# A change to a kernel

A Trainium2 kernel in raw Bass. Each change is traced through the code before it is run; then its result is given, and at the end why.

## The inputs

From the reference program:

~~~python
D_MODEL = 1024
BATCH = 1
SEQ = 4096
DEPTH = 1
N_MIXERS = 2
GRID_W = 64
N_FOURIER_GROUPS = 4
FOURIER_GROUP_DIM = D_MODEL // N_FOURIER_GROUPS
N_HEADS = 16
HEAD_DIM = D_MODEL // N_HEADS
WIN_ROWS = 8
WIN_COLS = 16
N_EXPERTS = 32
N_GROUPS = 4
EXPERTS_PER_GROUP = N_EXPERTS // N_GROUPS
TOP_K = 2
D_EXPERT = D_MODEL // 2
ROUTE_BLOCK = 256
DEEPNORM_ALPHA = (2 * DEPTH) ** 0.25
DEEPNORM_BETA = (8 * DEPTH) ** -0.25
LN_EPS = 1e-5
N_FOURIER_LAYERS = (DEPTH + N_MIXERS - 1) // N_MIXERS
N_NA_LAYERS = DEPTH // N_MIXERS
kernel_name = 'hybrid_fnet_natten_grouped_moe_deepnorm'
_drawn_inputs = setup_inputs
def setup_inputs(seed: int = 0) -> dict:
    key = jax.random.key(seed)
    ks = jax.random.split(key, 14)
    f32 = jnp.float32
    def nrm(k, shape, scale):
        return jax.random.normal(k, shape, f32) * scale
    d_inv = D_MODEL ** -0.5
    return {
        'x': nrm(ks[0], (BATCH, SEQ, D_MODEL), 1.0),
        'fourier_w_in': nrm(ks[1], (N_FOURIER_LAYERS, D_MODEL, D_MODEL), d_inv),
        'fourier_w_out': nrm(ks[2], (N_FOURIER_LAYERS, D_MODEL, D_MODEL), d_inv * DEEPNORM_BETA),
        'na_w_qkv': nrm(ks[3], (N_NA_LAYERS, D_MODEL, 3 * D_MODEL), d_inv),
        'na_rpb': nrm(ks[4], (N_NA_LAYERS, N_HEADS, 2 * WIN_ROWS - 1, 2 * WIN_COLS - 1), 0.02),
        'na_w_out': nrm(ks[5], (N_NA_LAYERS, D_MODEL, D_MODEL), d_inv * DEEPNORM_BETA),
        'router_w': nrm(ks[6], (D_MODEL, N_EXPERTS), d_inv),
        'router_b': nrm(ks[7], (N_EXPERTS,), 0.01),
        'expert_w_gate': nrm(ks[8], (DEPTH, N_EXPERTS, D_MODEL, D_EXPERT), d_inv),
        'expert_w_up': nrm(ks[9], (DEPTH, N_EXPERTS, D_MODEL, D_EXPERT), d_inv),
        'expert_w_down': nrm(ks[10], (DEPTH, N_EXPERTS, D_EXPERT, D_MODEL), D_EXPERT ** -0.5 * DEEPNORM_BETA),
        'ln_g': 1.0 + nrm(ks[11], (DEPTH, 2, D_MODEL), 0.02),
        'ln_b': nrm(ks[12], (DEPTH, 2, D_MODEL), 0.02),
    }
def setup_inputs(seed=0):
    import zlib
    import numpy as np
    out = dict(_drawn_inputs(seed))
    spreads = {}
    factors = {}
    for name, (base, spread) in spreads.items():
        noise = np.random.default_rng([zlib.crc32(name.encode()), seed]).standard_normal(out[name].shape)
        drawn = base * np.exp(spread * noise) if base else spread * noise
        out[name] = __import__('jax').numpy.asarray(drawn.astype(out[name].dtype))
    for name, factor in factors.items():
        out[name] = (out[name] * factor).astype(out[name].dtype)
    return out
~~~

## The kernel

This version passes the check below. Parts that the changes do not touch are left out, as marked.

~~~python
from contextlib import ExitStack
import numpy as np
import concourse.bass as bass
from concourse import mybir
P = 128
S, D = 4096, 1024
N2 = S // P
GROUP_DIM = 256
NG = D // GROUP_DIM
CH = D // P
HALF = 512
E, EG, EPG = 32, 4, 8
F = 512
FC = F // P
PAIRS = P // 2
# ... lines 16 to 21 stand in the diff
FB = 4
ARENA = 16512
ALPHA = 2.0 ** 0.25
EPS = 1e-5
F32 = mybir.dt.float32
F32R = mybir.dt.float32r
I32 = mybir.dt.int32
# ... lines 29 to 31 left out
ds = bass.ds
def shape_constants():
# ... lines 34 to 70 left out
    before = (np.arange(P)[:, None] < np.arange(P)[None, :]) * 1.0
# ... lines 72 to 78 left out
    at, cols, off = {}, [], 0
    for name, a in parts:
        a = a.reshape(P, -1)
        at[name] = (off, off + a.shape[1])
# ... lines 83 to 86 left out
def own_wait(eng, sem, value, gate):
    eng.wait_ge(sem, value)
    eng.sem_inc(gate, 1)
PASSES = ((0, 0), (0, 1), (1, 0))
class Steps:
    def __init__(self, eng, sem):
        self.eng, self.sem, self.start, self.k = eng, sem, 0, 0
    def begin(self, start):
        self.start, self.k = start, 0
    def link(self, ins):
        self.k += 1
        ins.then_inc(self.sem, 1)
        self.eng.wait_ge(self.sem, self.start + self.k)
# ... lines 100 to 103 left out
def is_first(g, n=1):
    return isinstance(g, int) and g < n
# ... lines 106 to 109 left out
def tr_base(g):
    if isinstance(g, int) and g >= GROUPS - 1:
        return 8 * g if g == GROUPS - 1 else 8 * (GROUPS - 1) + 4
    return 8 * g + 4
def bcast(v, n):
    return bass.AP(v.tensor, v.offset, [[0, n]] + [list(d) for d in v.ap])
def rep_mid(v, n):
    return bass.AP(v.tensor, v.offset, [list(v.ap[0]), [0, n]] + [list(d) for d in v.ap[1:]])
def rep_last(v, n):
    return bass.AP(v.tensor, v.offset, [list(d) for d in v.ap] + [[0, n]])
def trunk_kernel(nc, x, w_in, w_out, router_w, router_b, w_gate, w_up, w_down, ln_g, ln_b,
# ... lines 121 to 128 stand in the diff
            return t[:, :]
        class Row:
            def __init__(self, kib, end):
                self.byte, self.end = int(kib * 1024), int(end * 1024)
            def take(self, name, cols, dt=F32):
                self.byte, lo = self.byte + (cols * 4 + 31) // 32 * 32, self.byte
                assert self.byte <= self.end, name
                return at(name, lo / 1024, cols, dt)
        def sem(name):
            return ctx.enter_context(nc.semaphore(name))
        A = [at("a_hi", 0, CH * D, F32R), at("a_lo", 32, CH * D, F32R)]
# ... lines 140 to 158 left out
        grow = Row(192, 200)
        rw, m2s = grow.take("rw", CH * E), grow.take("m2s", 2 * 2 * P)
        wgu = [[at(f"wgu{b}_{n}", kib, 2 * CH * F, F32R).rearrange("p (m c f) -> p m c f", m=2, c=CH)
                for n, kib in (("hi", lo), ("lo", lo + 32))] for b, lo in enumerate((0, 128))]
        wd = [at(f"wd_{n}", kib, FC * D, F32R).rearrange("p (c f) -> p c f", c=FC)
              for n, kib in (("hi", 64), ("lo", 80))]
        mxT = [at(f"mxT_{n}", kib, D, F32R).rearrange("p (c n) -> p c n", c=CH)
               for n, kib in (("hi", 96), ("lo", 100))]
        hidT = [at(f"hidT_{n}", kib, F, F32R).rearrange("p (c n) -> p c n", c=FC)
                for n, kib in (("hi", 104), ("lo", 106))]
# ... lines 169 to 194 stand in the diff
                return v.rearrange("p (a b) -> p a b", a=dims[0])
            if len(dims) == 3:
                return v.rearrange("p (a b c) -> p a b c", a=dims[0], b=dims[1])
            return v
        lnst, lnmv = small("lnst", FB, 2, 6), small("lnmv", FB, 2)
        lnstd, lnrs, lnsh = small("lnstd", FB), small("lnrs", FB), small("lnsh", FB)
        sc, sel, sel2, eq, rank, msum = (small(n, 2, E) for n in ("sc", "sel", "sel2", "eq", "rank", "msum"))
        onehot = [small("onehot0", 2, E), small("onehot1", 2, E)]
        top = [small("top0", 2, EG), small("top1", 2, EG)]
# ... lines 204 to 209 stand in the diff
            return cst[:, lo:hi]
        f1, ident, before, ones = (cview(n) for n in ("f1", "ident", "before", "ones"))
        first, firstg, ebase, steps = (cview(n) for n in ("first", "firstg", "ebase", "steps"))
# ... lines 213 to 220 stand in the diff
        w_out_s = w_out_t.rearrange("p (c n) -> p c n", c=CH)
        fold = fold_t.rearrange("p (m c g n) -> p m c g n", m=2, c=CH, g=NG)
# ... lines 223 to 230 left out
        rows = rows_t.rearrange("p (b s d) -> p b s d", b=2, s=2)
        hT = hT_t.rearrange("p (c n) -> p c n", c=CH)
        xrow_s = xrow.rearrange("p (d c) -> p c d", c=CH)
        pairs = [ctx.enter_context(nc.psum_tensor(f"ps{i}", [P, D], F32)) for i in range(4)]
        bank = [pairs[i // 2][:, (i % 2) * HALF:(i % 2 + 1) * HALF] for i in range(8)]
        psP, psQ, psX, psR = pairs
        psG, psY, psX0, psX1 = bank[0], pairs[1], bank[4], bank[5]
        psU = bank[1][:, 0:F // 2], bank[7][:, 0:F // 2]
        psH = bank[6][:, 0:2 * P], bank[0][:, 0:2 * P]
        c_in = sem("c_in")
        rb_in = sem("rb_in")
        wo_in, wi_in = sem("wo_in"), sem("wi_in")
        folded_e, folded_o = sem("folded_e"), sem("folded_o")
        x_in = [sem("x_in0"), sem("x_in1")]
        y1_out = [sem("y1_out0"), sem("y1_out1")]
        job_ps, job_act, job_dve = sem("job_ps"), sem("job_act"), sem("job_dve")
        yt_in = [sem("yt_in0"), sem("yt_in1")]
        rows_in = [sem("rows_in0"), sem("rows_in1")]
        xj_ps, xj_ev = sem("xj_ps"), sem("xj_ev")
        q_ps, p_ps, q_ev, p_ev, q_used = (sem(n) for n in ("q_ps", "p_ps", "q_ev", "p_ev", "q_used"))
# ... lines 251 to 258 stand in the diff
        dve_gate, pool_gate = sem("dve_gate"), sem("pool_gate")
        edge_ok, edge_read, edge_zero = sem("edge_ok"), sem("edge_read"), sem("edge_zero")
        tab_ok = sem("tab_ok")
# ... lines 262 to 268 stand in the diff
            sem(n) for n in ("silu_ok", "hida_ok", "hidb_ok", "h0_ps", "h1_ps", "hh_ev", "hl_ev"))
# ... lines 270 to 277 stand in the diff
        JOB_AB = JOB_S1 + 2 * N2
        AB_JOBS = 4 * CH
        def phase0_dst(j):
            h = slice(j % 2 * HALF, (j % 2 + 1) * HALF)
# ... lines 282 to 287 left out
        def ab_dst(j, part):
            return (A, B)[j // 16][part][:, j % 16 // 2, j % 2 * HALF:(j % 2 + 1) * HALF]
        def s2_src(jj):
            return psX[:, (jj % 2) * HALF:(jj % 2 + 1) * HALF].rearrange(
                "p (c q m n) -> p c q m n", c=2, q=2, m=2)
        def s2_dst(part, m, jj):
            return xt[part][:, m, 2 * jj:2 * jj + 2, :].rearrange("p c (q n) -> p c q n", q=2)
# ... lines 295 to 302 stand in the diff
                tile(lo + 1, 2 * i + b, b, lo, 1, last)
                with eng.If(hi > lo + 2):
                    with eng.Fori(lo + 2, hi) as t:
                        tile(t, 2 * i + b, b, lo, 2, last)
            with eng.Fori(0, E // 2 - 1) as i:
                for b in range(2):
                    expert(i, b)
            expert(E // 2 - 1, 0)
            expert(E // 2 - 1, 1, last=True)
        block = ctx.enter_context(nc.Block())
        @block.sync
        def _(sp):
            for b in range(2):
                sp.sem_inc(y1_out[b], 16)
            sp.dma_start(cst[:, :], consts).then_inc(c_in, 16)
            sp.dma_start(w_out_s, w_out.rearrange("(c p) n -> p c n", p=P)).then_inc(wo_in, 16)
            sp.dma_start(w_in_s, w_in.rearrange("(c p) n -> p c n", p=P)).then_inc(wi_in, 16)
            x_v = x.rearrange("(p n) d -> p n d", n=N2)
            def load_x(i, b):
                sp.dma_start(xch[:, b], x_v[:, ds(4 * i + 2 * b, 2), :]).then_inc(x_in[b], 16)
            load_x(0, 0)
            load_x(0, 1)
# ... lines 325 to 333 stand in the diff
                sp.dma_start(yd[:, ds(4 * i + 2 * b, 2), :], ych[:, b]).then_inc(y1_out[b], 16)
            STEPS = N2 // 4
            with sp.Fori(0, STEPS - 1) as i:
                for b in range(2):
                    sp.wait_ge(job_ps, JOB_S1 + 8 * i + 4 * b + 4)
# ... lines 339 to 342 left out
            for b in range(2):
                sp.wait_ge(y1_out[b], 16 * STEPS + 16)
            def load_yt(g, i, b, first=False):
                if not first:
                    sp.wait_ge(xj_ps, s2_base(g - 2) + 4)
                sp.dma_start(yt[:, b], yd_v[:, ds(2 * g, 2), :]).then_inc(yt_in[b], 16)
                sp.dma_start(m2t[:, b], m2[:, ds(2 * g, 2), :]).then_inc(yt_in[b], 16)
            yd_v = yd.rearrange("(q a) n d -> (a n) q d", a=4)
# ... lines 351 to 357 stand in the diff
            sp.dma_start(rwv, router_w.rearrange("(c p) e -> p c e", p=P)).then_inc(rb_in, 16)
            sp.dma_start(lng[:, :], bcast(ln_g[0], P)).then_inc(ln_in, 16)
            sp.dma_start(lnb[:, :], bcast(ln_b[0], P)).then_inc(ln_in, 16)
# ... lines 361 to 363 left out
            with sp.Fori(1, GROUPS // 2 - 1) as i:
# ... lines 365 to 367 left out
            for b in range(2):
                store_h(GROUPS - 2 + b, b)
# ... lines 370 to 397 stand in the diff
                for b in range(FB):
                    load_fin(FB * i + b, i, b)
        @block.tensor
        def _(pe):
# ... lines 402 to 478 left out
            def second_stage(g, i, b):
                base_j = s2_base(g)
                pe.wait_ge(yt_in[b], 32 * i + 32)
                for jj in range(4):
# ... lines 483 to 488 left out
                    for c in range(2):
                        for q in range(2):
                            lo = (jj % 2) * HALF + c * 256 + q * P
# ... lines 492 to 496 left out
            def product(g, m, ps, w, free, done, edge_row=False):
# ... lines 498 to 511 left out
                mm.then_inc(done, 1)
            def turn_rows(g, b, base_j):
                for s in range(2):
                    pe.wait_ge(h_ok, 2 * g + 1 + s)
                    for hh in range(2):
# ... lines 517 to 520 left out
                        for c in range(4):
                            lo = (jj % 2) * HALF + c * P
# ... lines 523 to 527 left out
                    if s == 0 and not is_first(g):
                        pe.wait_ge(sg_ok, g)
# ... lines 530 to 532 left out
                    mm.then_inc(lg_ps, 1)
            def ranks(g):
                pe.wait_ge(m_ok, g + 1)
# ... lines 536 to 540 left out
                nc.tensor.matmul(r2, ones, msum[:, 1], start=False, stop=True).then_inc(rk_ps, 1)
# ... lines 542 to 566 left out
            pe.sem_inc(x1_ps, 1)
            pe.sem_inc(y1_ps, 1)
            pe.wait_ge(p_ev, GROUPS)
            pe.wait_ge(q_ev, GROUPS)
            pe.wait_ge(xj_ev, tr_base(GROUPS) + 4)
            pe.wait_ge(tab_ok, 1)
            def turn_x(half, done):
# ... lines 574 to 577 left out
                mm.then_inc(done, 1)
            def turn_hidden(half, done):
# ... lines 580 to 582 left out
                mm.then_inc(done, 1)
# ... lines 584 to 590 left out
            def tile(t, e, b, lo, kind, last):
# ... lines 592 to 600 left out
                pe.wait_ge(xrow_in, 16 * t + 32)
                turn_x(0, x0_ps)
                pe.wait_ge(hidb_ok, t + 1)
                turn_hidden(1, h1_ps)
                turn_x(1, x1_ps)
                pe.wait_ge(wlo_ok, PIECES * e + PIECES)
                pe.wait_ge(ya_ok, t + 1)
                pe.wait_ge(yd_ok, t + 1)
                for h in range(2):
                    cols = slice(h * HALF, (h + 1) * HALF)
                    for n, (l, r) in enumerate(PASSES):
                        if h == 0 and n != 1:
                            pe.wait_ge(hh_ev if n == 0 else hl_ev, 2 * t + 2)
                        for c in range(FC):
                            mm = nc.tensor.matmul(psY[:, cols], hidT[l][:, c, :],
                                                  wd[r][:, c, cols],
                                                  start=(n == 0 and c == 0),
                                                  stop=(n == 2 and c == FC - 1))
                    mm.then_inc(y0_ps if h == 0 else y1_ps, 1)
# ... lines 620 to 626 stand in the diff
                act.wait_ge(job_ps, j + 1)
                nc.scalar.copy(dst, src).then_inc(job_act, 1)
# ... lines 629 to 631 left out
            with act.Fori(0, N2 // 4) as i:
# ... lines 633 to 642 left out
            for j in range(AB_JOBS):
                act.wait_ge(ab_ps, j + 1)
                nc.scalar.copy(ab_dst(j, 0), bank[j % 8]).then_inc(ab_hi, 1)
# ... lines 646 to 651 left out
            def empty_turn(base_j, g):
                for jj in range(4):
                    act.wait_ge(xj_ps, base_j + jj + 1)
                    if jj == 2 or (jj == 0 and not is_first(g)):
                        act.wait_ge(lg_ps, 2 * g + jj // 2)
                    hh = jj % 2
                    nc.scalar.copy(hT[:, 4 * hh:4 * hh + 4, :].rearrange("p c n -> p (c n)"),
                                   psX[:, (jj % 2) * HALF:(jj % 2 + 1) * HALF]).then_inc(xj_ev, 1)
            def scores(g):
                act.wait_ge(lg_ps, 2 * g + 2)
                if not is_first(g):
                    act.wait_ge(dest_ok, g)
                nc.scalar.activation(sc.rearrange("p s e -> p (s e)"), psR[:, 0:2 * E],
                                     ACT.Sigmoid).then_inc(sg_ok, 1)
            def group(g, b, last=False):
# ... lines 667 to 669 left out
                nc.scalar.copy(qs, psQ[:, :]).then_inc(q_ev, 1)
# ... lines 671 to 676 left out
                nc.scalar.activation(lnstd[:, 0:2], lnmv[:, 0:2, 1], ACT.Sqrt, bias=eps_c).then_inc(std_ok, 1)
                act.wait_ge(nrm_ok, g + 1)
                for s in range(2):
                    nc.scalar.activation(rows[:, b, s, :], rows[:, b, s, :], ACT.Identity,
                                         bias=lnsh[:, s:s + 1], scale=lnrs[:, s:s + 1]
# ... lines 682 to 685 left out
            nc.scalar.copy(edge[0][:, :, 0], xt[0][:, 1, :, 0].bitcast(F32)).then_inc(edge_read, 1)
            act.wait_ge(edge_read, 1)
            act.wait_ge(xl_ev, 4)
            nc.scalar.copy(xt[0][:, 1, :, 0], zer[:, 0:CH]).then_inc(edge_ok, 1)
# ... lines 690 to 698 left out
            def split(e, j, dst):
                act.wait_ge(wraw_in[j % SLOTS], 16 * (PIECES // SLOTS * e + j // SLOTS + 1))
                nc.scalar.copy(dst, wraw[:, j % SLOTS, :]).then_inc(whi_ok, 1)
# ... lines 702 to 704 left out
            def turn_x(t):
                for half, ps, done in ((0, psX0, x0_ps), (1, psX1, x1_ps)):
                    act.wait_ge(done, t + 1 + half)
                    nc.scalar.copy(mxT[0][:, 4 * half:4 * half + 4, :].rearrange("p c n -> p (c n)"),
                                   ps).then_inc(xh_ev, 1)
            def tile(t, e, b, lo, kind, last):
                if kind == 0:
                    act.wait_ge(y1_ps, lo + 1)
# ... lines 713 to 716 left out
                if kind < 2 and not last:
                    split_gu(e + 1, 1 - b, range(4 * kind, 4 * kind + 2))
                for half, done in ((0, h0_ps), (1, h1_ps)):
                    act.wait_ge(done, t + 1)
                    nc.scalar.copy(hidT[0][:, 2 * half:2 * half + 2, :].rearrange("p c n -> p (c n)"),
                                   psH[half]).then_inc(hh_ev, 1)
                turn_x(t + 1)
# ... lines 724 to 769 stand in the diff
            dve.wait_ge(wi_in, 16)
            nc.vector.tensor_tensor(foldq[:, 0, :, 1:P], w_in_g[:, :, 1:P],
                                    w_in_g[:, :, GROUP_DIM - 1:P:-1], ALU.add).then_inc(folded_e, 1)
# ... lines 773 to 812 left out
            def rows_ready(g, b, i):
# ... lines 814 to 830 left out
                nc.vector.scalar_tensor_tensor(lnsh[:, 0:2], lnmv[:, 0:2, 0], -1.0, lnrs[:, 0:2],
                                               ALU.mult, ALU.mult).then_inc(nrm_ok, 1)
                for s in range(2):
                    dve.wait_ge(hn_ok, 2 * g + s + 1)
                    nc.vector.tensor_tensor(rows[:, b, s, :], rows[:, b, s, :], lng[:, :],
                                            ALU.mult).then_inc(hg_ok, 1)
# ... lines 837 to 840 left out
            def choose(g):
                dve.wait_ge(sg_ok, g + 1)
# ... lines 843 to 858 left out
                link(nc.vector.tensor_tensor(geq, gsum, rep_last(gmax, EG), ALU.is_equal))
                link(nc.vector.tensor_tensor(geq, geq, rep_mid(firstg, 2), ALU.mult))
                link(nc.vector.tensor_reduce(gmax, geq, AX, ALU.max))
                link(nc.vector.tensor_tensor(geq, rep_mid(firstg, 2), rep_last(gmax, EG), ALU.is_equal))
                for k in range(2):
                    link(nc.vector.tensor_tensor(grp(onehot[k]), grp(onehot[k]), rep_last(geq, EPG),
                                                 ALU.mult))
                nc.vector.tensor_tensor(msum, onehot[0], onehot[1], ALU.add).then_inc(m_ok, 1)
            def place(g):
                for k in range(2):
# ... lines 869 to 876 stand in the diff
                    rep_mid(base[:, :], 2), ALU.add))
                link(nc.vector.tensor_tensor(base[:, :], base[:, :],
                                             psR[:, HALF + 2 * E:HALF + 3 * E], ALU.add))
                link(nc.vector.tensor_tensor(rank, rank, rep_mid(ebase, 2), ALU.add))
                for k in range(2):
# ... lines 882 to 892 stand in the diff
                    choose(g - 2)
                    place(g - 2)
                    assert step.k == ROUTE_STEPS, step.k
                if not (isinstance(g, int) and g == GROUPS - 1):
                    empty_s2(g + 1)
                rows_ready(g, b, i)
                if not is_first(g, 2):
                    assert step.k == ROUTE_STEPS + ROWS_STEPS
# ... lines 901 to 926 left out
            nc.vector.tensor_copy(tstart[0:1, :], cum[0:1, :]).then_inc(tab_ok, 1)
# ... lines 928 to 935 left out
            def turn_x(t):
                for half, ps in ((0, psX0), (1, psX1)):
                    hi, lo = (mxT[n][:, 4 * half:4 * half + 4, :].rearrange("p c n -> p (c n)")
                              for n in range(2))
                    dve.wait_ge(xh_ev, 2 * t + half + 1)
                    nc.vector.tensor_tensor(lo, ps, hi.bitcast(F32), ALU.subtract).then_inc(xlo_ev, 1)
            def tile(t, e, b, lo_t, kind, last):
# ... lines 943 to 947 left out
                for half, done, ok in ((0, ua_ps, hida_ok), (1, ub_ps, hidb_ok)):
                    cols = slice(half * F // 2, (half + 1) * F // 2)
                    dve.wait_ge(done, t + 1)
                    if half == 0:
                        dve.wait_ge(silu_ok, t + 1)
                    nc.vector.tensor_tensor(hid[:, cols], sgate[:, cols], psU[half],
                                            ALU.mult).then_inc(ok, 1)
                for half in range(2):
                    hi, lo = (hidT[n][:, 2 * half:2 * half + 2, :].rearrange("p c n -> p (c n)")
                              for n in range(2))
                    dve.wait_ge(hh_ev, 2 * t + half + 1)
                    nc.vector.tensor_tensor(lo, psH[half],
                                            hi.bitcast(F32), ALU.subtract).then_inc(hl_ev, 1)
                turn_x(t + 1)
# ... lines 962 to 969 stand in the diff
            dve.wait_ge(ln2_in, 32)
            def invert(t, b):
                dve.wait_ge(fstd_ok, t + 1)
# ... lines 973 to 1017 stand in the diff
                                    w_in_g[:, :, GROUP_DIM - 1:P:-1], ALU.subtract).then_inc(folded_o, 1)
# ... lines 1019 to 1025 stand in the diff
                for s in range(2):
                    pool.indirect_dma_start(
                        rows[:, b, s, :], None, x,
                        bass.IndirectOffsetOnAxis(ap=rowg[:, 2 * b + s:2 * b + s + 1], axis=0)
                    ).then_inc(rows_in[b], 16)
# ... lines 1031 to 1038 stand in the diff
                        pool.indirect_dma_start(
                            lists, bass.IndirectOffsetOnAxis(ap=desti[:, 2 * s + k:2 * s + k + 1], axis=0),
                            payg[:, 4 * s + 2 * k:4 * s + 2 * k + 2], None).then_inc(list_out, 16)
            def shift(g, b):
                for s in range(2):
                    pool.wait_ge(hg_ok, 2 * g + s + 1)
                    nc.gpsimd.tensor_tensor(rows[:, b, s, :], rows[:, b, s, :], lnb[:, :],
                                            ALU.add).then_inc(h_ok, 1)
            def group(g, b, i):
                fetch(g, i, b)
                if not is_first(g, 2):
# ... lines 1050 to 1059 stand in the diff
                for b in range(2):
                    group(2 * i + b, b, i)
            for b in range(2):
# ... lines 1063 to 1103 stand in the diff
                nc.gpsimd.tensor_tensor(fin_r[:, b, :], fin_r[:, b, :], lnb2,
                                        ALU.add).then_inc(fh_ok, 1)
                if not is_first(i):
                    own_wait(pool, fin_out[b], 16 * i, pool_gate)
                nc.gpsimd.tensor_copy(rowg[:, b:b + 1], rowix[:, ds(t, 1)]).then_inc(rowg_ok, 1)
                pool.wait_ge(fh_ok, t + 1)
                own_wait(pool, rowg_ok, GROUPS + t + 1, pool_gate)
                pool.indirect_dma_start(
                    out, bass.IndirectOffsetOnAxis(ap=rowg[:, b:b + 1], axis=0),
                    fin_r[:, b, :], None).then_inc(fin_out[b], 16)
# ... lines 1114 to 1118 left out
            for b in range(FB):
                pool.wait_ge(fin_out[b], 16 * (TILES // FB))
# ... lines 1121 to 1143 left out
~~~

## The check

Each version is built for the chip and then run in the instruction-level simulator with its race detector on. The run must end, and the outputs must be finite and agree with the reference within bounds. A version can fail by a data race, a semaphore race, a deadlock, NaN or inf, wrong values, a read of memory that it has not written, or a refusal by the build. The simulator fills memory that was never written with NaN and refuses most reads of bytes that still belong to an earlier tile. The race detector takes semaphore waits and drains, with what follows from them, as order. Queue order serves between TensorE's matmuls and transposes, except in the row-tile case below; on another engine it does not order a compute instruction's write after an earlier compute instruction's read, whatever the distance. It also counts as data races, when nothing orders them, two engines on one PSUM bank and 32-partition quadrant, reads included; two matmuls from different row tiles of one tiling mode into one bank and quadrant; and two Pool instructions in which different Q7 cores both read or both write the same 16 partitions, the cores being counted from each operand's start partition. A wait on an engine's compute instruction covers its earlier compute instructions. Most reads of SBUF or PSUM bytes last written under another tensor's name are refused, padding included.

## Change 1, to the kernel above

~~~diff
--- before.py
+++ after.py
@@ -16,6 +16,9 @@
 GROUPS = PAIRS // 4
 TILES = S // P
 RANKS = S
+BLOCKS = RANKS // P
+LANE_BITS = P.bit_length() - 1
+ENTRY_BITS = (E * BLOCKS).bit_length() - 1
 MAX_TILES = 2 * TILES + 2 * E
 SLOTS = 4
 PIECES, GU_PIECES = 12, 8
@@ -121,8 +124,8 @@
                  consts, const_at, m2, row_of, out):
     yd = nc.dram_tensor("first_stage", [P, N2, D], F32).ap()
     hd = nc.dram_tensor("h_rows", [S, D], F32).ap()
-    lists = nc.dram_tensor("expert_lists", [E * RANKS, 2], I32).ap()
-    ye = nc.dram_tensor("expert_out", [2 * S + P, D], F32).ap()
+    lists = nc.dram_tensor("expert_lists", [P * E * BLOCKS, 2], I32).ap()
+    acc = nc.dram_tensor("sums", [S + P, D], F32).ap()
     with ExitStack() as ctx:
         def at(name, kib, cols, dt=F32):
             t = nc.alloc_sbuf_tensor_at(name, [P, cols], dt, offset=ARENA + int(kib * 1024))
@@ -169,26 +172,26 @@
         xrow = at("xrow", 108, D)
         wraw = at("wraw", 112, SLOTS * D).rearrange("p (s d) -> p s d", s=SLOTS)
         yrow, sgate, hid = at("yrow", 192, D), at("sgate", 196, F), at("hid", 198, F)
-        fin_y = at("fin_y", 0, FB * 2 * D).rearrange("p (b k d) -> p b k d", b=FB, k=2)
         fin_r = at("fin_r", 128, FB * D).rearrange("p (b d) -> p b d", b=FB)
         lng2, lnb2 = at("lng2", 160, D), at("lnb2", 164, D)
         keep = Row(200, 207.8)
         cst = keep.take("cst", consts.shape[1])
         rowix = keep.take("rowix", TILES, I32)
-        pay = keep.take("pay", TILES * 2 * 2, I32)
-        gates = keep.take("gates", TILES * 2)
+        pay = keep.take("pay", TILES, I32)
         base = keep.take("base", E)
         tstart = keep.take("tstart", E + 1, I32)
         desti = keep.take("desti", 4, I32)
         payg = keep.take("payg", 8, I32)
+        entry_t = keep.take("entries", 2 * 2 * BLOCKS, I32)
         rowg = keep.take("rowg", FB, I32)
-        ix = keep.take("ix", 2, I32)
+        ixg = keep.take("ixg", 1, I32)
         sx = keep.take("sx", 1, I32)
-        eps_c = keep.take("eps_c", 1)
+        sxn = keep.take("sxn", 1, I32)
+        eps_c, eps2_c = keep.take("eps_c", 1), keep.take("eps2_c", 1)
         zer = keep.take("zer", E)
         rb = keep.take("rb", E)
         mid = keep.take("mid", CH * NG)
-        padl = keep.take("padl", 2 * P, I32)
+        padl = keep.take("padl", 2 * BLOCKS, I32)
         def small(name, *dims):
             v = (keep if name.startswith("ln") else grow).take(name, int(np.prod(dims)))
             if len(dims) == 2:
@@ -204,6 +207,7 @@
         kmax, gsum, geq = (small(n, 2, EG) for n in ("kmax", "gsum", "geq"))
         gmax, gden = small("gmax", 2), small("gden", 2)
         gk, destf = small("gk", 2, 2), small("destf", 2, 2)
+        dint, dlane = grow.take("dint", 4, I32), grow.take("dlane", 4, I32)
         ntile, cum = small("ntile", E), small("cum", E + 1)
         def cview(name):
             lo, hi = const_at[name]
@@ -213,8 +217,8 @@
         cs = cview("cs").rearrange("p (m k n) -> p m k n", m=2, k=2)
         alt = cview("alt").rearrange("p (g n) -> p g n", g=NG)
         m2t = m2s[:, :].rearrange("p (b q n) -> p b q n", b=2, q=2)
-        payv = pay[:, :].rearrange("p (t k w) -> p t k w", t=TILES, k=2)
-        gatev = gates[:, :].rearrange("p (t k) -> p t k", t=TILES)
+        paygv = payg[:, :].rearrange("p (s k w) -> p s k w", s=2, k=2)
+        entries = entry_t.rearrange("p (b r w) -> p b r w", b=2, w=2)
         rwv = rw.rearrange("p (c e) -> p c e", c=CH)
         w_in_s = w_in_t.rearrange("p (c n) -> p c n", c=CH)
         w_in_g = w_in_t.rearrange("p (q n) -> p q n", n=GROUP_DIM)
@@ -251,8 +255,8 @@
         var_ok, std_ok, nrm_ok, hn_ok, hg_ok, h_ok = (
             sem(n) for n in ("var_ok", "std_ok", "nrm_ok", "hn_ok", "hg_ok", "h_ok"))
         h_out = [sem("h_out0"), sem("h_out1")]
-        lg_ps, sg_ok, m_ok, rk_ps, dest_ok, list_out = (
-            sem(n) for n in ("lg_ps", "sg_ok", "m_ok", "rk_ps", "dest_ok", "list_out"))
+        lg_ps, sg_ok, m_ok, rk_ps, gate_ok, dest_ok, list_out = (
+            sem(n) for n in ("lg_ps", "sg_ok", "m_ok", "rk_ps", "gate_ok", "dest_ok", "list_out"))
         pad_made, pad_out, pay_made = sem("pad_made"), sem("pad_out"), sem("pay_made")
         ln_in, rowg_ok, payg_ok, made = (sem(n) for n in ("ln_in", "rowg_ok", "payg_ok", "made"))
         dve_step = sem("dve_step")
@@ -262,7 +266,8 @@
         ab_ps, ab_hi, ab_lo, xl_ev = sem("ab_ps"), sem("ab_hi"), sem("ab_lo"), sem("xl_ev")
         wraw_in = [sem(f"wraw_in{n}") for n in range(SLOTS)]
         whi_ok, wlo_ok = sem("whi_ok"), sem("wlo_ok")
-        ix_in, xrow_in, y_out, sx_ok = sem("ix_in"), sem("xrow_in"), sem("y_out"), sem("sx_ok")
+        entries_in, spare_out = [sem("entries_in0"), sem("entries_in1")], sem("spare_out")
+        xrow_in, y_out, ixg_ok, sx_ok = sem("xrow_in"), sem("y_out"), sem("ixg_ok"), sem("sx_ok")
         g_ps, ua_ps, ub_ps, x0_ps, x1_ps, xh_ev, xlo_ev = (
             sem(n) for n in ("g_ps", "ua_ps", "ub_ps", "x0_ps", "x1_ps", "xh_ev", "xlo_ev"))
         silu_ok, hida_ok, hidb_ok, h0_ps, h1_ps, hh_ev, hl_ev = (
@@ -270,8 +275,8 @@
         y0_ps, y1_ps, ya_ok, yd_ok = (sem(n) for n in ("y0_ps", "y1_ps", "ya_ok", "yd_ok"))
         ln2_in = sem("ln2_in")
         fin_in = [sem(f"fin_in{b}") for b in range(FB)]
-        fa_ok, fs_ok, fstd_ok, fn_ok, fnn_ok, fg_ok, fb_ok, fh_ok = (
-            sem(n) for n in ("fa_ok", "fs_ok", "fstd_ok", "fn_ok", "fnn_ok", "fg_ok", "fb_ok", "fh_ok"))
+        fstd_ok, fn_ok, fnn_ok, fg_ok, fb_ok, fh_ok = (
+            sem(n) for n in ("fstd_ok", "fn_ok", "fnn_ok", "fg_ok", "fb_ok", "fh_ok"))
         fin_out = [sem(f"fin_out{b}") for b in range(FB)]
         JOB_TR = 18
         JOB_S1 = JOB_TR + 18
@@ -295,8 +300,14 @@
         def gu_piece(b, part, j):
             w = wgu[b][part][:, j // 4]
             return w[:, 2 * (j % 4):2 * (j % 4) + 2, :].rearrange("p c f -> p (c f)")
-        def expert_tiles(eng, tile):
+        def block_of(t, lo):
+            return (t - lo).with_bounds(min_val=0, max_val=BLOCKS - 1) if t is not lo else 0
+        def gate_of(t, b, lo):
+            return entries[:, b, ds(block_of(t, lo), 1), 1].bitcast(F32)
+        def expert_tiles(eng, tile, entries_wanted=True):
             def expert(i, b, last=False):
+                if entries_wanted:
+                    eng.wait_ge(entries_in[b], 16 * i + 16)
                 lo = eng.value_load(tstart[0:1, ds(2 * i + b, 1)], min_val=0, max_val=MAX_TILES)
                 hi = eng.value_load(tstart[0:1, ds(2 * i + b + 1, 1)], min_val=2, max_val=MAX_TILES)
                 tile(lo, 2 * i + b, b, lo, 0, last)
@@ -325,9 +336,9 @@
             sp.dma_start(rowix[:, :], row_of).then_inc(c_in, 16)
             sp.dma_start(rb[:, :], bcast(router_b, P)).then_inc(rb_in, 16)
             sp.wait_ge(pad_made, 1)
-            pads = lists.rearrange("(b p r) w -> b p (r w)", p=P, r=P)
-            for b in range(E * RANKS // (P * P)):
-                sp.dma_start(pads[b], padl).then_inc(pad_out, 16)
+            sp.dma_start(lists.rearrange("(p e r) w -> p e (r w)", p=P, e=E),
+                         bass.AP(padl.tensor, padl.offset,
+                                 [list(padl.ap[0]), [0, E], [1, 2 * BLOCKS]])).then_inc(pad_out, 16)
             def store_y(i, b):
                 sp.wait_ge(job_act, jobs_even(JOB_S1 + 4 * b + 3) + 4 * i)
                 sp.wait_ge(job_dve, jobs_odd(JOB_S1 + 4 * b + 3) + 4 * i)
@@ -351,7 +362,9 @@
             def store_h(g, b):
                 sp.wait_ge(h_ok, 2 * g + 2)
                 sp.dma_start(hd_v[:, ds(2 * g, 2), :], rows[:, b]).then_inc(h_out[b], 16)
+                sp.dma_start(acc_v[:, ds(2 * g, 2), :], rows[:, b]).then_inc(h_out[b], 16)
             hd_v = hd.rearrange("(t p) d -> p t d", p=P)
+            acc_v = acc[0:S, :].rearrange("(t p) d -> p t d", p=P)
             sp.wait_ge(ab_ps, AB_JOBS)
             load_yt(0, 0, 0, first=True)
             load_yt(1, 0, 1, first=True)
@@ -370,28 +383,40 @@
             wg_v = w_gate.rearrange("e (p h c) f -> p e h (c f)", p=P, h=4)
             wu_v = w_up.rearrange("e (p h c) f -> p e h (c f)", p=P, h=4)
             wd_v = w_down.rearrange("e (c p) f -> p e c f", p=P)
-            def load_expert(e):
+            lists_v = lists.rearrange("(p e r) w -> p e (r w)", p=P, e=E)
+            def load_entries(e, b):
+                sp.dma_start(entry_t[:, b * 2 * BLOCKS:(b + 1) * 2 * BLOCKS].rearrange(
+                    "p (o w) -> p o w", o=1), lists_v[:, ds(e, 1), :]).then_inc(entries_in[b], 16)
+            def load_expert(e, b):
                 for j in range(PIECES):
                     if not is_first(e) or j >= SLOTS:
                         sp.wait_ge(wlo_ok, PIECES * e + j - SLOTS + 1)
                     w, h = (wg_v, wu_v, wd_v)[j // 4], j % 4
                     sp.dma_start(wraw[:, j % SLOTS:j % SLOTS + 1, :], w[:, ds(e, 1), h, :]
                                  ).then_inc(wraw_in[j % SLOTS], 16)
+                    if j == 4 and not is_first(e, 2):
+                        done = sp.value_load(tstart[0:1, ds(e - 1, 1)], min_val=2, max_val=MAX_TILES)
+                        sp.wait_ge(ya_ok, done + 2)
+                        sp.wait_ge(yd_ok, done + 2)
+                        load_entries(e, b)
             sp.wait_ge(p_ps, GROUPS)
-            load_expert(0)
-            with sp.Fori(1, E) as e:
-                load_expert(e)
+            load_expert(0, 0)
+            sp.wait_ge(list_out, 64 * GROUPS)
+            load_entries(0, 0)
+            load_entries(1, 1)
             sp.wait_ge(tab_ok, 1)
+            load_expert(1, 1)
+            with sp.Fori(1, E // 2) as i:
+                for b in range(2):
+                    load_expert(2 * i + b, b)
             total = sp.value_load(tstart[0:1, E:E + 1], min_val=2 * E, max_val=MAX_TILES)
-            sp.wait_ge(y_out, total * 16 + 16)
+            sp.wait_ge(y_out, total * 16 + 32)
             sp.dma_start(lng2, bcast(ln_g[1], P)).then_inc(ln2_in, 16)
             sp.dma_start(lnb2, bcast(ln_b[1], P)).then_inc(ln2_in, 16)
-            ye_v = ye[0:2 * S, :].rearrange("(t p k) d -> p t k d", p=P, k=2)
             def load_fin(t, i, b):
                 if not is_first(i):
                     sp.wait_ge(fin_out[b], 16 * i)
-                sp.dma_start(fin_r[:, b:b + 1, :], hd_v[:, ds(t, 1), :]).then_inc(fin_in[b], 16)
-                sp.dma_start(fin_y[:, b:b + 1], ye_v[:, ds(t, 1)]).then_inc(fin_in[b], 16)
+                sp.dma_start(fin_r[:, b:b + 1, :], acc_v[:, ds(t, 1), :]).then_inc(fin_in[b], 16)
             for b in range(FB):
                 load_fin(b, 0, b)
             with sp.Fori(1, TILES // FB) as i:
@@ -620,7 +645,7 @@
             pe.wait_ge(xrow_in, 16)
             turn_x(0, x0_ps)
             turn_x(1, x1_ps)
-            expert_tiles(pe, tile)
+            expert_tiles(pe, tile, entries_wanted=False)
         @block.scalar
         def _(act):
             def empty(dst, src, j):
@@ -724,46 +749,31 @@
                 if kind < 2 and not last:
                     split_gu(e + 1, 1 - b, range(4 * kind + 2, 4 * kind + 4))
                 act.wait_ge(y0_ps, t + 1)
-                act.wait_ge(y_out, 16 * t + 16)
-                nc.scalar.copy(yrow[:, 0:HALF], psY[:, 0:HALF]).then_inc(ya_ok, 1)
+                act.wait_ge(y_out, 16 * t + 32)
+                nc.scalar.mul(yrow[:, 0:HALF], psY[:, 0:HALF], gate_of(t, b, lo)).then_inc(ya_ok, 1)
             act.wait_ge(p_ps, GROUPS)
             split_gu(0, 0, range(GU_PIECES))
             act.wait_ge(tab_ok, 1)
             turn_x(0)
             expert_tiles(act, tile)
-            def scale(t, i, b):
-                act.wait_ge(fin_in[b], 32 * i + 32)
-                nc.scalar.mul(fin_r[:, b, :], fin_r[:, b, :], ALPHA).then_inc(fa_ok, 1)
             def deviation(t, b):
                 act.wait_ge(fn_ok, t + 1)
                 nc.scalar.activation(lnstd[:, b:b + 1], lnmv[:, b, 1:2], ACT.Sqrt,
-                                     bias=eps_c).then_inc(fstd_ok, 1)
+                                     bias=eps2_c).then_inc(fstd_ok, 1)
             def normalize(t, b):
                 act.wait_ge(fnn_ok, t + 1)
                 nc.scalar.activation(fin_r[:, b, :], fin_r[:, b, :], ACT.Identity,
                                      bias=lnsh[:, b:b + 1], scale=lnrs[:, b:b + 1]).then_inc(fg_ok, 1)
-            def fin(t, i, b):
-                if not is_first(t):
-                    deviation(t - 1, (b - 1) % FB)
-                if not is_first(TILES - 1 - t if isinstance(t, int) else t):
-                    scale(t + 1, i if b < FB - 1 else i + 1, (b + 1) % FB)
-                if not is_first(t):
-                    normalize(t - 1, (b - 1) % FB)
-            scale(0, 0, 0)
-            for b in range(FB):
-                fin(b, 0, b)
-            with act.Fori(1, TILES // FB - 1) as i:
+            with act.Fori(0, TILES // FB) as i:
                 for b in range(FB):
-                    fin(FB * i + b, i, b)
-            for b in range(FB):
-                fin(TILES - FB + b, TILES // FB - 1, b)
-            deviation(TILES - 1, FB - 1)
-            normalize(TILES - 1, FB - 1)
+                    deviation(FB * i + b, b)
+                    normalize(FB * i + b, b)
         @block.vector
         def _(dve):
             step = Steps(dve, dve_step)
             link = step.link
             nc.vector.memset(eps_c, EPS)
+            nc.vector.memset(eps2_c, EPS / ALPHA ** 2)
             nc.vector.memset(base[:, :], 0.0)
             nc.vector.memset(zer, 0.0).then_inc(made, 1)
             dve.wait_ge(c_in, 32)
@@ -869,8 +879,12 @@
                     link(nc.vector.tensor_tensor(eq, sc, onehot[k], ALU.mult))
                     link(nc.vector.tensor_reduce(gk[:, :, k], eq, AX, ALU.add))
                 link(nc.vector.tensor_tensor(gden, gk[:, :, 0], gk[:, :, 1], ALU.add))
+                link(nc.vector.tensor_scalar(gden, gden, ALPHA, None, ALU.mult))
                 link(nc.vector.reciprocal(gden, gden))
-                nc.vector.tensor_tensor(gatev[:, ds(2 * g, 2), :], gk, rep_last(gden, 2), ALU.mult)
+                if not is_first(g):
+                    dve.wait_ge(list_out, 64 * g)
+                nc.vector.tensor_tensor(paygv[:, :, :, 1].bitcast(F32), gk, rep_last(gden, 2),
+                                        ALU.mult).then_inc(gate_ok, 1)
                 dve.wait_ge(rk_ps, g + 1)
                 link(nc.vector.tensor_tensor(
                     rank, psR[:, HALF:HALF + 2 * E].rearrange("p (s e) -> p s e", s=2),
@@ -882,11 +896,13 @@
                     link(nc.vector.tensor_tensor(eq, rank, onehot[k], ALU.mult))
                     link(nc.vector.tensor_reduce(
                         destf[:, :, k], eq, AX, ALU.add))
-                if not is_first(g):
-                    dve.wait_ge(list_out, 64 * g)
-                nc.vector.tensor_copy(desti[:, :], destf.rearrange("p s k -> p (s k)")).then_inc(dest_ok, 1)
+                link(nc.vector.tensor_copy(dint, destf.rearrange("p s k -> p (s k)")))
+                link(nc.vector.tensor_scalar(dlane, dint, P - 1, ENTRY_BITS, ALU.bitwise_and,
+                                             ALU.logical_shift_left))
+                link(nc.vector.tensor_scalar(dint, dint, LANE_BITS, None, ALU.logical_shift_right))
+                nc.vector.tensor_tensor(desti[:, :], dint, dlane, ALU.bitwise_or).then_inc(dest_ok, 1)
                 dve.wait_ge(dest_ok, g + 1)
-            ROWS_STEPS, ROUTE_STEPS = 3, 33
+            ROWS_STEPS, ROUTE_STEPS = 3, 37
             def group(g, b, i):
                 if not is_first(g, 2):
                     step.begin(2 * ROWS_STEPS + (ROUTE_STEPS + ROWS_STEPS) * (g - 2))
@@ -962,8 +978,9 @@
                 if kind < 2 and not last:
                     split_gu(e + 1, 1 - b, range(4 * kind + 2, 4 * kind + 4))
                 dve.wait_ge(y1_ps, t + 2)
-                dve.wait_ge(y_out, 16 * t + 16)
-                nc.vector.tensor_copy(yrow[:, HALF:D], psY[:, HALF:D]).then_inc(yd_ok, 1)
+                dve.wait_ge(y_out, 16 * t + 32)
+                nc.vector.tensor_scalar(yrow[:, HALF:D], psY[:, HALF:D], gate_of(t, b, lo_t), None,
+                                        ALU.mult).then_inc(yd_ok, 1)
             split_gu(0, 0, range(GU_PIECES))
             turn_x(0)
             expert_tiles(dve, tile)
@@ -973,45 +990,33 @@
                 link(nc.vector.reciprocal(lnrs[:, b:b + 1], lnstd[:, b:b + 1]))
                 nc.vector.scalar_tensor_tensor(lnsh[:, b:b + 1], lnmv[:, b, 0:1], -1.0,
                                                lnrs[:, b:b + 1], ALU.mult, ALU.mult).then_inc(fnn_ok, 1)
-            def add_experts(t, b):
-                dve.wait_ge(fa_ok, t + 1)
-                for k in range(2):
-                    a = nc.vector.scalar_tensor_tensor(fin_r[:, b, :], fin_y[:, b, k, :],
-                                                       gates[:, ds(2 * t + k, 1)], fin_r[:, b, :],
-                                                       ALU.mult, ALU.add)
-                    if k == 0:
-                        link(a)
-                a.then_inc(fs_ok, 1)
-                dve.wait_ge(fs_ok, t + 1)
+            def normal(t, i, b):
+                dve.wait_ge(fin_in[b], 16 * i + 16)
                 statistics(fin_r[:, b, :], b).then_inc(fn_ok, 1)
             def gain(t, b):
                 dve.wait_ge(fg_ok, t + 1)
                 nc.vector.tensor_tensor(fin_r[:, b, :], fin_r[:, b, :], lng2,
                                         ALU.mult).then_inc(fb_ok, 1)
-            def fin(t, b):
-                step.begin(start + 3 * t - 1 if not is_first(t) else start)
+            def fin(t, i, b):
+                step.begin(start + 2 * t if is_first(t) else start + 2 * t - 1)
+                normal(t, i, b)
                 if not is_first(t):
                     invert(t - 1, (b - 1) % FB)
-                add_experts(t, b)
-                if not is_first(t):
                     gain(t - 1, (b - 1) % FB)
             start = step.start + step.k
             for b in range(FB):
-                fin(b, b)
+                fin(b, 0, b)
             with dve.Fori(1, TILES // FB) as i:
                 for b in range(FB):
-                    fin(FB * i + b, b)
-            step.begin(start + 3 * TILES - 1)
+                    fin(FB * i + b, i, b)
+            step.begin(start + 2 * TILES - 1)
             invert(TILES - 1, FB - 1)
             gain(TILES - 1, FB - 1)
         @block.gpsimd
         def _(pool):
-            nc.gpsimd.iota(padl.rearrange("p (r w) -> p r w", w=2), [[1, P], [2 * S, 2]], base=0,
-                           channel_multiplier=0).then_inc(pad_made, 1)
-            nc.gpsimd.iota(payv[:, :, :, 0], [[P, TILES], [0, 2]], base=0,
-                           channel_multiplier=1).then_inc(pay_made, 1)
-            nc.gpsimd.iota(payv[:, :, :, 1], [[2 * P, TILES], [1, 2]], base=0,
-                           channel_multiplier=2).then_inc(pay_made, 1)
+            nc.gpsimd.iota(padl.rearrange("p (r w) -> p r w", w=2), [[0, BLOCKS], [0, 2]], base=S,
+                           channel_multiplier=1).then_inc(pad_made, 1)
+            nc.gpsimd.iota(pay[:, :], [[P, TILES]], base=0, channel_multiplier=1).then_inc(pay_made, 1)
             pool.wait_ge(wi_in, 16)
             nc.gpsimd.memset(foldq[:, 1, :, 0:1], 0.0).then_inc(folded_o, 1)
             nc.gpsimd.tensor_tensor(foldq[:, 1, :, 1:P], w_in_g[:, :, 1:P],
@@ -1019,7 +1024,7 @@
             def fetch(g, i, b):
                 if not is_first(g, 2):
                     pool.wait_ge(xj_ps, tr_base(g - 1) + 4)
-                    pool.wait_ge(h_out[b], 16 * i)
+                    pool.wait_ge(h_out[b], 32 * i)
                 nc.gpsimd.tensor_copy(rowg[:, 2 * b:2 * b + 2], rowix[:, ds(2 * g, 2)]
                                       ).then_inc(rowg_ok, 1)
                 own_wait(pool, rowg_ok, g + 1, pool_gate)
@@ -1031,8 +1036,10 @@
             def list_tokens(g):
                 if not is_first(g):
                     pool.wait_ge(list_out, 64 * g)
-                nc.gpsimd.tensor_copy(payg[:, :], pay[:, ds(8 * g, 8)]).then_inc(payg_ok, 1)
+                nc.gpsimd.tensor_copy(paygv[:, :, :, 0], rep_last(pay[:, ds(2 * g, 2)], 2)
+                                      ).then_inc(payg_ok, 1)
                 pool.wait_ge(payg_ok, g + 1)
+                pool.wait_ge(gate_ok, g + 1)
                 own_wait(pool, dest_ok, g + 1, pool_gate)
                 for s in range(2):
                     for k in range(2):
@@ -1050,10 +1057,10 @@
                     list_tokens(g - 2)
                 shift(g, b)
             pool.wait_ge(c_in, 32)
-            pool.wait_ge(pay_made, 2)
+            pool.wait_ge(pay_made, 1)
             pool.wait_ge(ab_ps, AB_JOBS)
             pool.wait_ge(ln_in, 32)
-            pool.wait_ge(pad_out, 16 * (E * RANKS // (P * P)))
+            pool.wait_ge(pad_out, 16)
             group(0, 0, 0)
             group(1, 1, 0)
             with pool.Fori(1, GROUPS // 2 - 1) as i:
@@ -1063,41 +1070,47 @@
                 group(GROUPS - 2 + b, b, GROUPS // 2 - 1)
             list_tokens(GROUPS - 2)
             list_tokens(GROUPS - 1)
-            lists_v = lists.rearrange("(r p) w -> r p w", p=P)
             pool.wait_ge(p_ps, GROUPS)
-            pool.wait_ge(list_out, 64 * GROUPS)
             for b in range(2):
-                pool.wait_ge(h_out[b], 16 * (GROUPS // 2))
+                pool.wait_ge(h_out[b], 32 * (GROUPS // 2))
             pool.wait_ge(tab_ok, 1)
-            nc.gpsimd.memset(yrow[:, 0:HALF], 0.0).then_inc(ya_ok, 1)
-            nc.gpsimd.memset(yrow[:, HALF:D], 0.0).then_inc(yd_ok, 1)
-            nc.gpsimd.iota(sx[:, :], [[0, 1]], base=2 * S, channel_multiplier=1).then_inc(sx_ok, 1)
-            pool.wait_ge(sx_ok, 1)
+            nc.gpsimd.iota(sx[:, :], [[0, 1]], base=S, channel_multiplier=1).then_inc(sx_ok, 1)
+            nc.gpsimd.iota(sxn[:, :], [[0, 1]], base=S, channel_multiplier=1).then_inc(sx_ok, 1)
+            nc.gpsimd.memset(yrow[:, :], 0.0).then_inc(ya_ok, 2)
+            pool.wait_ge(ya_ok, 2)
+            pool.dma_start(acc[S:S + P, :], yrow[:, :]).then_inc(spare_out, 16)
+            pool.wait_ge(spare_out, 16)
             def gather(t):
                 own_wait(pool, x1_ps, t + 1, pool_gate)
-                pool.indirect_dma_start(xrow, None, hd, bass.IndirectOffsetOnAxis(ap=ix[:, 0:1], axis=0)
+                pool.indirect_dma_start(xrow, None, hd, bass.IndirectOffsetOnAxis(ap=ixg[:, 0:1], axis=0)
                                         ).then_inc(xrow_in, 16)
             def scatter(t):
                 pool.wait_ge(ya_ok, t + 1)
                 own_wait(pool, yd_ok, t + 1, pool_gate)
-                pool.indirect_dma_start(ye, bass.IndirectOffsetOnAxis(ap=sx[:, 0:1], axis=0),
-                                        yrow, None).then_inc(y_out, 16)
-                pool.wait_ge(y_out, 16 * t + 16)
+                pool.wait_ge(sx_ok, 2)
+                pool.indirect_dma_start(acc, bass.IndirectOffsetOnAxis(ap=sx[:, 0:1], axis=0),
+                                        yrow, None, compute_op=ALU.add).then_inc(y_out, 16)
+                own_wait(pool, y_out, 16 * t + 16, pool_gate)
+                nc.gpsimd.tensor_copy(sx[:, :], sxn[:, :]).then_inc(sx_ok, 1)
+                own_wait(pool, sx_ok, 2 * t + 3, pool_gate)
             def tile(t, e, b, lo, kind, last):
-                r = (e * (RANKS // P) + (t - lo)).with_bounds(
-                    min_val=0, max_val=E * RANKS // P - 1)
-                pool.dma_start(ix[:, :].rearrange("p (o w) -> p o w", o=1),
-                               lists_v[ds(r, 1)].rearrange("o p w -> p o w")).then_inc(ix_in, 16)
-                pool.wait_ge(ix_in, 16 * t + 16)
+                if not is_first(t):
+                    own_wait(pool, x1_ps, t + 1, pool_gate)
+                nc.gpsimd.tensor_copy(ixg[:, :], entries[:, b, ds(block_of(t, lo), 1), 0]
+                                      ).then_inc(ixg_ok, 1)
+                own_wait(pool, ixg_ok, t + 1, pool_gate)
                 gather(t)
                 scatter(t)
-                own_wait(pool, xrow_in, 16 * t + 16, pool_gate)
-                nc.gpsimd.tensor_copy(sx[:, :], ix[:, 1:2]).then_inc(sx_ok, 1)
-                own_wait(pool, sx_ok, t + 2, pool_gate)
+                nc.gpsimd.tensor_copy(sxn[:, :], ixg[:, :]).then_inc(sx_ok, 1)
+                own_wait(pool, sx_ok, 2 * t + 4, pool_gate)
             expert_tiles(pool, tile)
             total = pool.value_load(tstart[0:1, E:E + 1], min_val=2 * E, max_val=MAX_TILES)
             gather(total)
             scatter(total)
+            pool.wait_ge(ya_ok, total + 2)
+            own_wait(pool, yd_ok, total + 2, pool_gate)
+            pool.indirect_dma_start(acc, bass.IndirectOffsetOnAxis(ap=sx[:, 0:1], axis=0),
+                                    yrow, None, compute_op=ALU.add).then_inc(y_out, 16)
             pool.wait_ge(ln2_in, 32)
             def fin(t, i, b):
                 pool.wait_ge(fb_ok, t + 1)
~~~

### Trace

1. Hunks in order.
- Constants: BLOCKS = 32, LANE_BITS = 7, ENTRY_BITS = 10.
- DRAM: `lists` is laid out as (p e r); `ye` becomes `acc` [S+P, D]; `hd` stays [S, D].
- SBUF: `fin_y`, `gates`, `ix` go; `entry_t`, `ixg`, `sxn`, `eps2_c`, `dint`, `dlane` come; `pay`, `padl` shrink.
- Semaphores: `gate_ok`, `entries_in`, `spare_out`, `ixg_ok` are new; `ix_in`, `fa_ok`, `fs_ok` go.
- `expert_tiles`: waits on `entries_in`.
- SP: one pad DMA, a second store into `acc`, entry loads, `y_out` target 16·total+32.
- PE: only `entries_wanted=False`.
- ACT and DVE: `yrow` is scaled by a gate, `y_out` target is 16t+32; final phase is shorter.
- DVE routing: gates go into `payg`, destinations are bit-permuted, ROUTE_STEPS is 37.
- Pool: new iotas, one `yrow` memset, spare-row DMA, accumulating scatter delayed by one tile more, a last scatter.

2. Space in `keep`. `pay` falls from 512 to 128 bytes, `gates` loses 256, `padl` falls from 1024 to 256, `ix` loses 32. `entry_t` adds 512 and three small names add 32 each. The net is 1408 removed, plus 32 for `ix`, against 608 added, so it shrinks. In `grow`, `dint` and `dlane` add 64 bytes, which is small growth.

3. List layout. For d = e·4096 + rank, `dlane` = (d & 127) << 10 and `dint` = d >> 7 = 32e + block. The OR gives lane·1024 + 32e + block, which is the row order of `"(p e r) w"`. The pad source [p], [0, 32], [1, 64] matches the destination p, 32, 64. Bitwise operations on int32 pass raw bits, and the float-to-int copy comes first. This layout is coherent.

4. Route steps. Added links: the ALPHA `tensor_scalar`, the `dint` copy, `dlane`, and the shift of `dint`, four in all. The gate product and the `desti` write were not links before and are not now. 33 + 4 = 37, as `ROUTE_STEPS = 3, 37` says.

5. `payg`: does DVE overwrite it while the indirect DMAs still read it? `dve.wait_ge(list_out, 64 * g)` now stands before the gate write, and the later `desti` write follows it. Pool writes word 0 after its own `list_out` wait and DVE writes word 1, so the bytes differ. `pool.wait_ge(gate_ok, g + 1)` precedes the DMAs.

6. `h_out`: `store_h` now makes two DMAs of 16, so group pair i expects 32·i. `fetch` waits 32·i and the last wait is 32·(GROUPS // 2). Both agree.

7. SP order at the start of the experts. `load_expert(0, 0)` piece 11 needs `wlo_ok` ≥ 8, which DVE's `split_gu(0, 0, range(8))` supplies before its `expert_tiles`. Then `list_out` ≥ 64·GROUPS is reached by Pool's list writes. `load_entries(0, 0)` gives `entries_in[0]` = 16, which meets the wait 16·0+16. No cycle here.

8. The output pipeline. Intended counts: the last scatter follows waits at total+2 on both `ya_ok` and `yd_ok`, and ACT and DVE give one each per tile. Both therefore need a starting value of 2. `load_entries` with `done + 2` says the same, as does `y_out` ≥ 16·total + 32 after total+2 scatters. The index path agrees: `sx` holds spare rows for scatters 0 and 1 and tile 0's rows for scatter 2.

9. Who gives the starting values? The removed lines were `memset(yrow[:, 0:HALF], 0.0).then_inc(ya_ok, 1)` and `memset(yrow[:, HALF:D], 0.0).then_inc(yd_ok, 1)`. The new line is `nc.gpsimd.memset(yrow[:, :], 0.0).then_inc(ya_ok, 2)`. No added line increments `yd_ok` except DVE's `tensor_scalar(yrow[:, HALF:D], ...).then_inc(yd_ok, 1)`.

10. Could an unprinted, unchanged line raise `yd_ok`? Had one done so in the passing version, `yd_ok` would have begun at 2, and the old `scatter(1)`, waiting for 2, would have read `yrow[:, HALF:D]` without waiting for DVE's tile 0 write. That would be a race on `yrow` in a version that passes. So the removed memset was the only source, and `yd_ok` now begins at 0.

11. Run tile 0.
- Pool: `ya_ok` = 2, spare DMA done, `ixg` copied, `x1_ps` ≥ 1 from `pe.sem_inc(x1_ps, 1)`, `gather(0)` issued. `scatter(0)` then passes `ya_ok` ≥ 1 and stops at `own_wait(pool, yd_ok, t + 1, ...)`, needing 1.
- PE: stops at `pe.wait_ge(yd_ok, t + 1)`, needing 1, before its first psY matmul.
- DVE: waits `y1_ps` ≥ 2; PE's `sem_inc` gave 1, and the second comes from the psY matmuls PE cannot reach. It would then wait `y_out` ≥ 32, which Pool cannot give.
DVE is the only engine that could raise `yd_ok`, and it waits on PE. The cycle closes on every schedule.

12. Would PE's unchanged waits at t+1 race if both began at 2? PE tile t waits `hidb_ok` ≥ t+1 first. DVE issues that increment after its tile t−1 read of psY, and after `silu_ok`, whose place in ACT is unprinted. The DVE half is thus covered, since a wait on an engine's compute instruction covers its earlier compute instructions. This does not matter before step 11's stall.

13. Pad entries. `padl` holds S + p in both words. `gather` reads `hd` at that index, while `hd` has only S = 4096 rows; the old pads held row numbers 0 to 127 for the gather. A partly filled block would therefore read past the end of `hd`. When is that met? Tile 0 is expert 0's block 0; 8192 assignments over 32 experts average 256, so block 0 is probably full. The first padded block is probably tile 1 or later, and Pool never leaves tile 0.

14. Earlier phases: `pay_made` (now 1) and `pad_out` (now 16) have matching waits. The two `sx_ok` iotas give 2, met by `pool.wait_ge(sx_ok, 2)`. `is_first(e, 2)` keeps entry loads out of experts 0 and 1. None stops the run before tile 0.

15. Ranking. The missing start of `yd_ok` is certain and stops PE, Pool and DVE in tile 0. The out-of-range gather would come before it only if expert 0 had fewer than 128 tokens. The forecast is a deadlock, with the out-of-bounds read as a lesser possibility.

Verdict before the run: it deadlocks (chance of passing: 3 in 100).

### Result

The version deadlocked.

~~~text
DeadlockException: Deadlock detected!
simulate(): machine quiescent with 27 timeline(s) still parked — deadlock:
  core 0 I-2340: parked on SemWait { wait: SyncWait { sync_type: semaphore, id: 166, ant_name: Some("xrow_in"), wait_mode: sem_ge_reg, wait_value: None, wait_reg: Some("PE_tmp_2337") }, receive_overhead_ns: 29 }
  core 0 I-347: parked on SemWait { wait: SyncWait { sync_type: semaphore, id: 162, ant_name: Some("wlo_ok"), wait_mode: sem_ge_imm, wait_value: Some(15), wait_reg: None }, receive_overhead_ns: 0 }
  core 0 I-4419: parked on SemWait { wait: SyncWait { sync_type: semaphore, id: 181, ant_name: Some("h1_ps"), wait_mode: sem_ge_reg, wait_value: None, wait_reg: Some("Activation_tmp_4387") }, receive_overhead_ns: 8 }
[cut]
~~~

## Trying a fix

Steps 9 to 11 found it: `yd_ok` never starts. `xrow_in` parks PE because `scatter(0)` blocks `gather(1)`; `h1_ps` parks ACT; `wlo_ok` 15 is SP's expert 1, piece 6. The list is cut. Step 13's pad rows and step 12's PE counts are mended too.

~~~diff
--- before.py
+++ after.py
@@ -124,5 +124,5 @@
                  consts, const_at, m2, row_of, out):
     yd = nc.dram_tensor("first_stage", [P, N2, D], F32).ap()
-    hd = nc.dram_tensor("h_rows", [S, D], F32).ap()
+    hd = nc.dram_tensor("h_rows", [S + P, D], F32).ap()
     lists = nc.dram_tensor("expert_lists", [P * E * BLOCKS, 2], I32).ap()
     acc = nc.dram_tensor("sums", [S + P, D], F32).ap()
@@ -364,5 +364,5 @@
                 sp.dma_start(hd_v[:, ds(2 * g, 2), :], rows[:, b]).then_inc(h_out[b], 16)
                 sp.dma_start(acc_v[:, ds(2 * g, 2), :], rows[:, b]).then_inc(h_out[b], 16)
-            hd_v = hd.rearrange("(t p) d -> p t d", p=P)
+            hd_v = hd[0:S, :].rearrange("(t p) d -> p t d", p=P)
             acc_v = acc[0:S, :].rearrange("(t p) d -> p t d", p=P)
             sp.wait_ge(ab_ps, AB_JOBS)
@@ -630,6 +630,6 @@
                 turn_x(1, x1_ps)
                 pe.wait_ge(wlo_ok, PIECES * e + PIECES)
-                pe.wait_ge(ya_ok, t + 1)
-                pe.wait_ge(yd_ok, t + 1)
+                pe.wait_ge(ya_ok, t + 2)
+                pe.wait_ge(yd_ok, t + 2)
                 for h in range(2):
                     cols = slice(h * HALF, (h + 1) * HALF)
@@ -1079,6 +1079,8 @@
             nc.gpsimd.memset(yrow[:, :], 0.0).then_inc(ya_ok, 2)
             pool.wait_ge(ya_ok, 2)
+            pool.sem_inc(yd_ok, 2)
             pool.dma_start(acc[S:S + P, :], yrow[:, :]).then_inc(spare_out, 16)
-            pool.wait_ge(spare_out, 16)
+            pool.dma_start(hd[S:S + P, :], yrow[:, :]).then_inc(spare_out, 16)
+            pool.wait_ge(spare_out, 32)
             def gather(t):
                 own_wait(pool, x1_ps, t + 1, pool_gate)
~~~

Both counts now start at 2, so the two zero scatters pass and PE's waits at t + 2 again mean that tile t - 1 left psY. Pads gather written zero rows from S to S + P - 1. No on-chip space is added. The remaining risk is a fault in the accumulating scatter or the final phase, which no run has reached; their counts agree on paper, so a pass is likelier than not. Chance of passing: 76 in 100.

The patched version passed the check.

The patched version passes, but it was not run on a chip. `pool.sem_inc(yd_ok, 2)` supplies the missing start and cures the deadlock, giving up no part of the change. The zero rows of `hd` and PE's waits at t + 2 were not tested alone. For DVE's half, `hidb_ok` already orders PE's write; for ACT's half this is likely, as it rests on left-out lines, so the t + 2 waits may be spare.

## Why change 1 failed

The rule comes from the code: a `wait_ge` that is still short of its count, and whose remaining increments all lie behind that same wait, never ends. Before the change, the second memset's `.then_inc(yd_ok, 1)` gave the count that `scatter(0)` needs without DVE. The merged memset starts only `ya_ok`. A chip would hang too (not run); the Trainium skill's page on debugging hangs names unsatisfiable semaphore waits as a cause.

The trace in hindsight. The forecast was right, and steps 9 to 11 reached the cause.

Step 11 is false in two details. "PE: stops at `pe.wait_ge(yd_ok, t + 1)`": it parks earlier, on `xrow_in` ≥ 32, which needs `gather(1)`. DVE "waits `y1_ps` ≥ 2": with ACT parked on `h1_ps`, DVE likely stops at `hh_ev` ≥ 2.

Step 10 inferred that no left-out line raises `yd_ok`; the deadlock agrees. Step 12 rested partly on the unprinted place of `silu_ok`. The patched version waits for t + 2 and does not settle it.

Step 13's second fault, gathering row S + p from `hd` of S rows, was not run. The patched version does not have it: `hd` has S + P rows there, and the last P are written with zeros.

To carry over. When instructions that start semaphores are merged, moved or removed, list their increments and check that every semaphore still gets the start that its waits need, then run the first tile of the pipeline with the new values.
